# A change to a kernel

A Trainium2 kernel in raw Bass. Each change is traced through the code before it is run; then its result is given, and at the end why.

## The inputs

From the reference program:

~~~python
D_MODEL = 1024
BATCH = 1
SEQ = 256
DEPTH = 1
RET_HEADS = 4
RET_QK_DIM = 128
RET_V_DIM = 256
RET_CHUNK = 128
RET_QK_W = RET_HEADS * RET_QK_DIM
RET_V_W = RET_HEADS * RET_V_DIM
NA_HEADS = 8
NA_HEAD_DIM = 64
NA_W = NA_HEADS * NA_HEAD_DIM
GRID_W = 64
NA_WIN_ROWS = 8
NA_WIN_COLS = 16
NA_Q_BLOCK_COLS = 16
NA_K_BLOCK_COLS = 32
NA_REL_ROWS = 2 * NA_WIN_ROWS - 1
NA_REL_COLS = 2 * NA_WIN_COLS - 1
D_FF = 2816
RMS_EPS = 1e-6
ROPE_BASE = 10000.0
NEG_INF = -1e30
MIX_SPLITS = (RET_QK_W, RET_QK_W, RET_V_W, RET_V_W, NA_W, NA_W, NA_W, D_MODEL, D_MODEL)
MIX_IN_W = sum(MIX_SPLITS)
DEPTH_2 = 2
N_MIXERS = 2
N_A = (DEPTH_2 + 1) // 2
N_B = DEPTH_2 // 2
WIDTH = 3 * D_MODEL // 2
LRU_HEADS = 12
LRU_BLOCK = WIDTH // LRU_HEADS
CONV_A = 4
CONV_B = 3
LRU_C = 8.0
NORM_EPS = 1e-6
_drawn_inputs = setup_inputs
def setup_inputs(seed=0):
    out = dict(first_inputs(seed))
    for name, value in second_inputs(seed + 1).items():
        if name != "x":
            out[name + "_2"] = value
    return out
def setup_inputs(seed=0):
    import zlib
    import numpy as np
    out = dict(_drawn_inputs(seed))
    spreads = {}
    factors = {'na_rel_bias': 8.0,
     'ffn2_post_norm': 3.031,
     'norm_g_2': 3.491,
     'a_conv_b_2': 3.123,
     'a_gate_b_2': 8.0,
     'final_g_2': 2.836}
    for name, (base, spread) in spreads.items():
        noise = np.random.default_rng([zlib.crc32(name.encode()), seed]).standard_normal(out[name].shape)
        drawn = base * np.exp(spread * noise) if base else spread * noise
        out[name] = __import__('jax').numpy.asarray(drawn.astype(out[name].dtype))
    for name, factor in factors.items():
        out[name] = (out[name] * factor).astype(out[name].dtype)
    return out
~~~

## The kernel

This version passes the check below. Parts that the changes do not touch are left out, as marked.

~~~python
from contextlib import ExitStack
import numpy as np
import concourse.bass as bass
from concourse import mybir
F32 = mybir.dt.float32
F32R = mybir.dt.float32r
ALU = mybir.AluOpType
ACT = mybir.ActivationFunctionType
P = 128
S = 256
T = S // P
DM = 1024
KD = DM // P
FF = 2816
W2 = 1536
CH = W2 // P
RH, RQ, RV = 4, 128, 256
NH, ND = 8, 64
GW, GR = 64, S // 64
WIN = 16
QB, KB = 16, 32
NB = GW // QB
# ... lines 23 to 28 stand in the diff
UNIT = 512
GROUP = 4 * UNIT
RING = 6
STAGES = [("f1_in", 22), ("f1_out", 11), ("mix_in", 26), ("na_out", 2), ("ret_out", 4), ("mix_out", 4),
          ("f2_in", 22), ("f2_out", 11), ("a_in", 12), ("a_out", 6), ("b_in", 24), ("b_out", 6)]
# ... lines 34 to 46 stand in the diff
SPLIT_COUNTS = [("t0", 4), ("f1_in", 2), ("t1", 4), ("yret", 4), ("merged", 4), ("t2", 4),
                ("f2_in", 2), ("t3", 4), ("gate", 6), ("t4", 4), ("b_in", 12)]
FIRST_SPLIT = {name: sum(n for _, n in SPLIT_COUNTS[:i]) for i, (name, _) in enumerate(SPLIT_COUNTS)}
STRAIGHT, CHUNKS = 4, 18
CHUNKS_BEFORE = {"f1_in": 0, "f2_in": CHUNKS}
A_STRAIGHT, A_PAIRS = 4, 8
B_STRAIGHT, B_PAIRS = 4, 20
RELEASE = []
for _name, _n in STAGES:
    for _g in range(_n):
        if _name in CHUNKS_BEFORE and _g >= STRAIGHT:
            RELEASE.append(("chunk", CHUNKS_BEFORE[_name] + _g - STRAIGHT + 1))
        elif _name == "a_in" and _g >= A_STRAIGHT:
# ... lines 60 to 65 stand in the diff
            else:
                RELEASE.append(("acc", FIRST_ACC[_name] + (_g // 2 if _name.endswith("_in") else 0) + 1))
        else:
            RELEASE.append(("used", 1 + sum(kind == "used" for kind, _ in RELEASE)))
NORMS = [(0, False, 0.0, None), (1, True, 0.5, "f1_out"), (2, True, 1.0, "mix_out"), (3, True, 0.5, "f2_out"),
         (4, False, 1.0, "a_out"), (5, False, 1.0, "b_out")]
NEXT_GROUP = [FIRST_GROUP[name] for name in ("f1_in", "mix_in", "f2_in", "a_in", "b_in")] + [NG]
# ... lines 73 to 79 left out
def build(nc, weights, x_in, gains, ident_in, rot_in, colmask_in, dist_in, decay_in, lam_in, bias_in, gate_w_in,
          gate_b_in, conv_a_in, conv_ab_in, conv_b_in, out):
    with ExitStack() as ctx:
        base = nc.sbuf_base + (-nc.sbuf_base) % 32
        cursor = [base]
        def at(name, shape, dt, offset):
            return nc.alloc_sbuf_tensor_at(name, shape, dt, offset=offset)
# ... lines 87 to 92 left out
        def sem(name):
            return ctx.enter_context(nc.semaphore(name))
        w_lo = at("w_lo", [P, RING, GROUP], F32R, cursor[0])
        raw = sb("raw", [P, RING, GROUP])
        w_hi = sb("w_hi", [P, RING, GROUP], F32R)
        xT = sb("xT", [P, KD, 2, S], F32R)
# ... lines 99 to 103 left out
        ident, gain0 = ident_gain[:, 0:P], ident_gain[:, P:P + KD]
# ... lines 105 to 130 left out
        area = cursor[0] + (base - cursor[0]) % 1024
# ... lines 132 to 145 left out
        nqT = at("nqT", [P, UNITS, P], F32, area)
        nkT = at("nkT", [P, NH // 2, S], F32, area + 8192)
        nv = at("nv", [P, T, NH * ND], F32, area + 12288)
        yretT_hi = at("yretT_hi", [P, KD, S], F32R, area)
        yretT_lo = at("yretT_lo", [P, KD, S], F32R, area + 24576)
        rqT = at("rqT", [P, RH, S], F32, area + 16384)
        rkT = at("rkT", [P, RH, S], F32, area + 20480)
        m_ret = at("m_ret", [P, T, DM], F32, area + 16384)
        rv = at("rv", [P, T, RH * RV], F32, area + 24576)
        ynaT_hi = at("ynaT_hi", [P, NH // 2, S], F32R, area + 12288)
# ... lines 156 to 161 stand in the diff
        stage = at("stage", [P, T, 512], F32, area + 53248)
        rot_b = at("rot_b", [P, T, 512], F32, area + 57344)
        dist = at("dist", [P, 2, T, S], F32, temp_at + 4096)
        bias_raw = at("bias_raw", [P, 2, GR, KB], F32, area + 61440)
        bias_m = at("bias_m", [P, 2, GR, KB], F32, area + 62464)
# ... lines 167 to 186 left out
        acc = ctx.enter_context(nc.psum_tensor("acc", [P, T, 2, UNIT], F32))
        aux = ctx.enter_context(nc.psum_tensor("aux", [P, 4, UNIT], F32))
        landed = [sem(f"landed{i}") for i in range(RING)]
# ... lines 190 to 196 left out
        lo_done = sem("lo_done")
        group_used = sem("group_used")
        acc_full = [sem(f"acc_full{t}") for t in range(T)]
        acc_free_act = [sem(f"acc_free_act{t}") for t in range(T)]
        acc_free_dve = [sem(f"acc_free_dve{t}") for t in range(T)]
# ... lines 202 to 212 left out
        bank_full = sem("bank_full")
        bank_hi = sem("bank_hi")
        bank_free = sem("bank_free")
# ... lines 216 to 235 left out
        pad_set = sem("pad_set")
        rot_done = sem("rot_done")
        s_full = sem("s_full")
        s_reduced = sem("s_reduced")
        p_ready = sem("p_ready")
        pT_full = sem("pT_full")
# ... lines 242 to 247 stand in the diff
        ret_sq = sem("ret_sq")
        ret_std_s = sem("ret_std_s")
        y_ret_ready = sem("y_ret_ready")
        ret_acc_full = sem("ret_acc_full")
# ... lines 252 to 258 left out
        pair_full = sem("pair_full")
# ... lines 260 to 265 left out
        b_half_full = sem("b_half_full")
# ... lines 267 to 280 left out
        def wait_acc_free(pe, t, n):
            a = ACC_ORDER[:n].count("A")
            v = n - a
            if a:
                pe.wait_ge(acc_free_act[t], a)
            if v:
                pe.wait_ge(acc_free_dve[t], v)
        def act_frees(t, instruction):
            instruction.then_inc(acc_free_act[t], 1)
        def pair_bank(b):
            return acc[:, b % 4 // 2, b % 2]
        block = ctx.enter_context(nc.Block())
        @block.sync
        def _(sp):
            def load_x(t, h):
                part = slice(h * DM // 2, (h + 1) * DM // 2)
# ... lines 297 to 303 stand in the diff
                        sp.dma_start(nv_b[b][r * KB:(r + 1) * KB, :], nv[first:first + KB, r // 2, :])\
                            .then_inc(nv_spread, 16)
            sp.dma_start(ident_gain[:], ident_in).then_inc(ident_landed, 16)
            load_x(0, 0)
            sp.dma_start(raw[:, 0, 0:GROUP // 2], weights[0][:, 0:GROUP // 2]).then_inc(half_landed, 16)
            load_x(1, 0)
            sp.dma_start(raw[:, 0, GROUP // 2:], weights[0][:, GROUP // 2:]).then_inc(landed[0], 16)
            load_x(0, 1)
            load_x(1, 1)
            for g in range(1, RING):
# ... lines 314 to 323 stand in the diff
                part = slice(h * DM // 2, (h + 1) * DM // 2)
                sp.dma_start(out[0:P, part], tmp[:, 0, part]).then_inc(stored, 16)
            sp.wait_ge(last_out_dve, 1)
            sp.dma_start(out[P:2 * P, DM // 2:], tmp[:, 1, DM // 2:]).then_inc(stored, 16)
            sp.wait_ge(stored, 16 * 2 * T)
        @block.gpsimd
        def _(pool):
# ... lines 331 to 340 left out
            for dst, src in ((colmask, colmask_in), (conv_a, conv_a_in), (conv_ab, conv_ab_in),
                             (conv_b, conv_b_in), (gate_b, gate_b_in), (rot, rot_in)):
                pool.dma_start(dst[:], src).then_inc(consts_in, 16)
# ... lines 344 to 355 left out
            pool.wait_ge(bank_full, FIRST_FILL["t1"] + 4)
            pool.dma_start(dist[:], dist_in).then_inc(dist_in_s, 16)
            g.memset(nqT[64:128, :, 0:64], 0.0).then_inc(pad_set, 1)
            pool.wait_ge(pad_set, 1)
            g.memset(nqT[0:64, :, 64:128], 0.0).then_inc(pad_set, 1)
            pool.wait_ge(pad_set, 2)
            def mask_bias(s):
                pool.wait_ge(bias_in_s[s % 2], 16 * (s // 2 + 1))
                if s == 0:
                    pool.wait_ge(consts_in, 16 * 8)
                if s >= 2:
                    pool.wait_ge(s_reduced, s - 1)
                g.tensor_tensor(bias_m[:, s % 2], bias_raw[:, s % 2],
                                colmask[:, KINDS[s % NB]].unsqueeze(1).to_broadcast([P, GR, KB]), ALU.add).then_inc(bias_ready, 1)
                if s + 2 < UNITS:
                    load_bias(s + 2)
            mask_bias(0)
# ... lines 373 to 382 stand in the diff
            pool.wait_ge(x_ready, 2 * 2 + 1)
            pool.dma_start(gate_w[:], gate_w_in).then_inc(gate_w_in_s, 16)
            pool.wait_ge(xn_ready, 16)
            load_gains(4, None, 7)
            def input_gates(chunks):
                for ch in chunks:
                    pool.wait_ge(g_taken, ch + 1)
                    step(g.tensor_tensor(ri[:, ch, 1], ri[:, ch, 1], u[:, ch], ALU.mult))
                    g.tensor_tensor(ri[:, ch, 1], ri[:, ch, 1], u[:, ch], ALU.add).then_inc(iu_ready, 1)
# ... lines 392 to 395 left out
        def _(act):
# ... lines 397 to 399 left out
            def round_group(g):
                act.wait_ge(landed[g % RING], 16 * (g // RING + 1))
                a.activation(w_hi[:, g % RING], raw[:, g % RING], ACT.Copy).then_inc(hi_done, 1)
# ... lines 403 to 406 left out
            def take_hi(stage_name, n, dst, bank, source=None, scale=1.0):
                act.wait_ge(bank_full, FIRST_FILL[stage_name] + n + 1)
                a.activation(dst, source if source is not None else aux[:, bank], ACT.Copy, scale=scale)\
                    .then_inc(bank_hi, 1)
            def norm(n, post, factor, stage_name):
                def root(t, which):
                    c = which * 2 + t
                    scale = rstd0[:, t:t + 1] if n == 1 and which == 0 else 1.0
# ... lines 415 to 418 left out
                def first(t):
                    if post:
                        act.wait_ge(acc_full[t], FIRST_ACC[stage_name] + 1)
                        root(t, 0)
                def second(t):
                    if post:
                        act.wait_ge(x_ready, 2 * (n - 1) + t + 1)
                    else:
                        act.wait_ge(acc_free_dve[t], ACC_ORDER[:FIRST_ACC[stage_name] + 1].count("V"))
                    root(t, 1)
                def parts(t):
                    if n == 5:
                        return
                    for h in range(2):
                        take_hi(f"t{n}", 2 * t + h, xT_hi[:, 4 * h:4 * h + 4, t * P:(t + 1) * P], 2 * t + h,
                                source=aux[:, 2 * t + h].rearrange("p (c q) -> p c q", c=4))
# ... lines 435 to 486 left out
            def swiglu(which, normed):
                st = f"{which}_in"
                g0, c0, f0 = FIRST_GROUP[st], FIRST_ACC[st], FIRST_FILL[st]
# ... lines 490 to 501 left out
                def hidden_hi(j, par):
                    act.wait_ge(bank_full, f0 + 1 + j)
                    dst = hT_hi[:, bass.ds(2 * j, 2), :] if not isinstance(j, int) else hT_hi[:, 2 * j:2 * j + 2, :]
# ... lines 505 to 533 left out
                if g0 == 0:
                    act.wait_ge(rstd0_row_full, 1)
                    a.activation(rstd0_row[:], aux[:, 2, 0:S], ACT.Copy).then_inc(rstd0_row_ready, 1)
# ... lines 537 to 552 left out
            g0, c0 = FIRST_GROUP["mix_in"], FIRST_ACC["mix_in"]
            def exp_step(s):
                act.wait_ge(s_reduced, s + 1)
                if s >= 2:
                    act.wait_ge(pT_full, s - 1)
                a.activation(prob[:, s % 2], neg_s[:, s % 2], ACT.Exp, bias=neg_max[:, s:s + 1], scale=-1.0,
                             accum_out=prob_sum[:, s:s + 1]).then_inc(p_ready, 1)
            def pair_hi(p):
                act.wait_ge(o_full, NB * (p + 1))
                if p == 0:
                    act.wait_ge(nv_spread, 16 * NB * GR)
                for e in range(2):
                    i = a.activation(ynaT_hi[64 * e:64 * e + 64, p, :], aux[64 * e:64 * e + 64, 3, e * S:(e + 1) * S],
                                     ACT.Copy)
                i.then_inc(y_hi, 1)
            def ret_squares(h):
                act.wait_ge(bank_full, FIRST_FILL["rp"] + h + 1)
# ... lines 570 to 576 left out
                act.wait_ge(ret_sq, h + 1)
            for c in range(13):
                for t in range(T):
                    par = c % 2
                    slot = 2 * c + t
# ... lines 582 to 594 stand in the diff
                        i = a.activation(y_ret[:, t, (c - 7) * 512:(c - 6) * 512], source, ACT.Tanh, scale=0.5)
                        i.then_inc(gate_ready[t], 1)
                    elif c >= 9:
                        dst, col = (m_ret, c - 9) if c < 11 else (m_na, c - 11)
                        act_frees(t, a.activation(dst[:, t, col * 512:(col + 1) * 512], source, ACT.Tanh, scale=0.5))
                    if 3 <= slot < 3 + RH:
# ... lines 601 to 610 stand in the diff
                        a.activation(ret_std[:], ret_sumsq[:], ACT.Sqrt, bias=eps4[:], scale=4.0 / RV)\
                            .then_inc(ret_std_s, 1)
# ... lines 613 to 619 stand in the diff
            for t in range(T):
                for h in range(2):
                    take_hi("merged", 2 * t + h, xT_hi[:, 4 * h:4 * h + 4, t * P:(t + 1) * P], 2 * t + h,
                            source=aux[:, 2 * t + h].rearrange("p (c q) -> p c q", c=4), scale=0.5)
                if t == 0:
                    round_to(FIRST_GROUP["mix_out"] + 4)
# ... lines 626 to 629 left out
            g0, c0, f0 = FIRST_GROUP["a_in"], FIRST_ACC["a_in"], FIRST_FILL["a_in"]
            def conv_start(f):
                if f < A_STRAIGHT:
                    act.wait_ge(bank_full, f0 + f + 1)
                else:
                    act.wait_ge(pair_full, f - A_STRAIGHT + 1)
                source = aux[:, f % 2] if f < A_STRAIGHT else pair_bank(f - A_STRAIGHT)
                for k in range(2):
                    ch = 2 * f + k
                    a.activation(u[:, ch], source[:, k * S:(k + 1) * S], ACT.Identity,
                                 bias=conv_ab[:, ch:ch + 1], scale=conv_a[:, ch, 3:4]).then_inc(conv_head, 1)
            def gates_of(ch):
                act.wait_ge(g_full, ch + 1)
                for k in range(2):
                    i = a.activation(ri[:, ch, k], aux[:, 2 + ch % 2, k * S:(k + 1) * S],
                                     ACT.Tanh if k else ACT.Sigmoid, bias=gate_b[:, ch, k:k + 1],
                                     scale=0.5 if k else 1.0)
                    if k == 1:
                        i.then_inc(g_taken, 1)
            def exp_tanh(ch):
                act.wait_ge(g_taken, ch + 1)
                a.activation(av[:, ch], ri[:, ch, 0], ACT.Exp, scale=lrate[:, ch:ch + 1]).then_inc(et_ready, 1)
                a.activation(ri[:, ch, 0], ri[:, ch, 0], ACT.Tanh, scale=lrate_half[:, ch:ch + 1]).then_inc(et_ready, 1)
# ... lines 653 to 656 left out
            def root(m):
                act.wait_ge(et_ready, 8 * (m + 1))
                a.activation(ri[:, 4 * m:4 * m + 4, 0], ri[:, 4 * m:4 * m + 4, 0], ACT.Sqrt,
                             bias=zero[:], scale=-1.0).then_inc(mult_ready, 1)
            def stage_columns(c, t):
                act.wait_ge(acc_full[t], c0 + c + 1)
                act_frees(t, a.activation(a_stage[c][:, t], acc[:, t, c], ACT.Copy))
            def gate_tanh(p):
                act.wait_ge(pair_full, p + 3)
                a.activation(yg[p], pair_bank(p + 2), ACT.Tanh, scale=0.5).then_inc(gate_tanh_ready, 1)
# ... lines 667 to 723 left out
            g0, c0, f0 = FIRST_GROUP["b_in"], FIRST_ACC["b_in"], FIRST_FILL["b_in"]
# ... lines 725 to 730 left out
            def b_hi(j, par):
                act.wait_ge(b_y_ready, 1 + j)
                dst = yT_hi[:, j, :] if isinstance(j, int) else yT_hi[:, bass.ds(j, 1), :].rearrange("p a q -> p (a q)")
# ... lines 734 to 783 left out
        def _(dve):
# ... lines 785 to 975 left out
            g0, c0 = FIRST_GROUP["mix_in"], FIRST_ACC["mix_in"]
            def copy_fill(name, n, copies):
                dve.wait_ge(bank_full, FIRST_FILL[name] + n + 1)
                for k, (dst, src) in enumerate(copies):
                    i = v.tensor_copy(dst, src)
                i.then_inc(bank_free, 1)
            def heads_of(bank):
                return aux[:, bank].rearrange("p (c q) -> p c q", c=4)
            def rotate(t, par, n):
                source = acc[:, t, par].rearrange("p (h s i) -> p h s i", h=RH, s=2)
                turned = rot_b[:, t].rearrange("p (h s i) -> p h s i", h=RH, s=2)
                v.tensor_tensor(stage[:, t].rearrange("p (a i) -> p a i", a=2 * RH),
                                acc[:, t, par].rearrange("p (a i) -> p a i", a=2 * RH),
                                rot[:, t, 0:1].to_broadcast([P, 2 * RH, 64]), ALU.mult)
                v.tensor_tensor(turned[:, :, 0], source[:, :, 1], rot[:, t, 2:3].to_broadcast([P, RH, 64]), ALU.mult)
                i = v.tensor_tensor(turned[:, :, 1], source[:, :, 0], rot[:, t, 1:2].to_broadcast([P, RH, 64]),
                                    ALU.mult)
                i.then_inc(acc_free_dve[t], 1)
            for c in range(13):
                for t in range(T):
                    par, slot = c % 2, 2 * c + t
                    if 2 <= slot < 2 + RH:
                        dve.wait_ge(dist_in_s, 16)
                        for h in (slot - 2,):
                            step(v.tensor_scalar(decay[:, h], dist[:, 0], log_gamma[:, h:h + 1], None, ALU.mult))
                            v.scalar_tensor_tensor(decay[:, h].rearrange("p a q -> p (a q)"),
                                                   dist[:, 1].rearrange("p a q -> p (a q)"),
# ... lines 1003 to 1032 stand in the diff
                        v.scalar_tensor_tensor(part, part, 1.0, acc[:, t, par], ALU.add, ALU.mult)\
                            .then_inc(acc_free_dve[t], 1)
# ... lines 1035 to 1041 stand in the diff
                        h = slot - 12
                        dve.wait_ge(bank_full, FIRST_FILL["rs"] + h + 1)
                        if h == 0:
                            dve.wait_ge(decay_done, RH)
# ... lines 1046 to 1052 stand in the diff
                            dve.wait_ge(o_full, s - 2)
                        v.tensor_copy(probT[:, (s - 1) % 2], aux[:, 2, 0:P]).then_inc(pT_copied, 1)
                    if 0 <= s < UNITS:
                        dve.wait_ge(s_full, s + 1)
# ... lines 1057 to 1059 left out
                        v.tensor_tensor_reduce(out=neg_s[:, s % 2], in0=aux[:, 1, 0:P],
                                               in1=bias_m[:, s % 2].rearrange("p a q -> p (a q)"), scale=-1.0,
                                               scalar=3e38, op0=ALU.add, op1=ALU.min,
                                               accum_out=neg_max[:, s:s + 1]).then_inc(s_reduced, 1)
                    if 0 <= s - 2 < UNITS and (s - 2) % NB == NB - 1:
                        p = (s - 2) // NB
                        dve.wait_ge(y_hi, p + 1)
                        for e in range(2):
                            rows, cols = slice(64 * e, 64 * e + 64), slice(e * S, (e + 1) * S)
                            i = v.tensor_tensor(ynaT_lo[rows, p, :], aux[rows, 3, cols],
                                                ynaT_hi[rows, p, :].bitcast(F32), ALU.subtract)
                        i.then_inc(y_taken, 1)
                    if 18 <= slot < 22:
# ... lines 1073 to 1077 left out
                        i.then_inc(bank_free, 1)
                        if h == RH - 1:
                            dve.wait_ge(bank_free, FIRST_FILL["rp"] + RH)
                    if slot == 22:
                        dve.wait_ge(ret_std_s, 1)
                        step(v.reciprocal(ret_rstd[:], ret_std[:]))
                        for tt in range(T):
                            for h in range(RH):
                                part = y_ret[:, tt, h * RV:(h + 1) * RV]
                                i = v.tensor_scalar(part, part, ret_rstd[:, tt, h:h + 1], None, ALU.mult)
                            i.then_inc(y_ret_ready, 1)
                    if slot in (24, 25):
                        tt = slot - 24
                        cols = slice(tt * P, (tt + 1) * P)
# ... lines 1092 to 1098 stand in the diff
                dve.wait_ge(acc_free_act[t], ACC_ORDER[:FIRST_ACC["na_out"]].count("A"))
                v.scalar_tensor_tensor(m_na[:, t], m_na[:, t], 1.0, acc[:, t].rearrange("p h n -> p (h n)"),
                                       ALU.add, ALU.mult).then_inc(acc_free_dve[t], 1)
            for t in range(T):
                dve.wait_ge(acc_free_dve[t], ACC_ORDER[:FIRST_ACC["na_out"] + 1].count("V"))
                if t == 1:
                    low_to(FIRST_GROUP["mix_out"] + 2)
                dve.wait_ge(ret_acc_full, t + 1)
# ... lines 1107 to 1116 left out
                for h in range(2):
                    cols, chunks = slice(t * P, (t + 1) * P), slice(4 * h, 4 * h + 4)
                    take_lo("merged", 2 * t + h, xT_lo[:, chunks, cols], xT_hi[:, chunks, cols], heads_of(2 * t + h),
                            scale=0.5)
# ... lines 1121 to 1123 left out
            g0, c0, f0 = FIRST_GROUP["a_in"], FIRST_ACC["a_in"], FIRST_FILL["a_in"]
            def conv_rest(f):
                dve.wait_ge(conv_head, 2 * f + 2)
                source = aux[:, f % 2] if f < A_STRAIGHT else pair_bank(f - A_STRAIGHT)
# ... lines 1128 to 1134 left out
                i.then_inc(bank_free if f < A_STRAIGHT else pair_taken, 1)
# ... lines 1136 to 1211 left out
            g0, c0, f0, q0 = FIRST_GROUP["b_in"], FIRST_ACC["b_in"], FIRST_FILL["b_in"], FIRST_SPLIT["b_in"]
# ... lines 1213 to 1321 left out
        def _(pe):
# ... lines 1323 to 1469 left out
            def first_columns(n, st):
                run = norm_transposes(n)
                g0 = FIRST_GROUP[st]
                def operand(t):
                    return lambda half: wait_operand(FIRST_FILL[f"t{n}"] + 2 * t + half + 1)
                wait_acc_free(pe, 0, FIRST_ACC[st])
                column_tile(g0, 0, 0, operand(0))
                column_tile(g0 + 2, 1, 0, lambda half: run(1) if half else None)
                wait_acc_free(pe, 1, FIRST_ACC[st])
                column_tile(g0, 0, 1, operand(1))
                column_tile(g0 + 2, 1, 1)
            def swiglu(which, n):
                st = f"{which}_in"
                g0, c0, f0 = FIRST_GROUP[st], FIRST_ACC[st], FIRST_FILL[st]
# ... lines 1484 to 1486 left out
                def hidden_transposes(j, par):
                    for t in range(T):
                        pe.wait_ge(acc_free_dve[t], prods0 + 1 + j)
                    pe.wait_ge(bank_free, f0 if isinstance(j, int) and j < 2 else f0 - 1 + j)
# ... lines 1491 to 1494 left out
                    i.then_inc(bank_full, 1)
                c_before = CHUNKS_BEFORE[st]
                def chunk(c):
                    pe.wait_ge(lo_done, g0 + STRAIGHT + c + 1)
                    if c < 2:
                        pe.wait_ge(acc_free_dve[c], n_dve + 2)
# ... lines 1501 to 1503 left out
                    for half in range(2):
                        dst = acc[:, c % 2, half]
# ... lines 1506 to 1520 left out
                def wait_chunk(g):
                    if g < STRAIGHT // 2:
                        pe.wait_ge(bank_free, f0 + g + 1)
# ... lines 1524 to 1526 left out
                          lambda t: pe.wait_ge(up_summed, c_before + CHUNKS - 1 + t))
            swiglu("f1", 0)
            g0, c0 = FIRST_GROUP["mix_in"], FIRST_ACC["mix_in"]
            def transposes(bank, source, n_free):
                pe.wait_ge(bank_free, n_free)
# ... lines 1532 to 1549 stand in the diff
            def prob_transposes(s):
                pe.wait_ge(p_scaled, s + 1)
                if s:
                    pe.wait_ge(pT_copied, s)
                m.transpose(aux[:, 2, 0:P], prob[:, s % 2], ident[:]).then_inc(pT_full, 1)
            def attend(s):
                p, b = s // NB, s % NB
                pe.wait_ge(pT_copied, s + 1)
                if s == 0:
                    pe.wait_ge(nv_spread, 16 * NB * GR)
                elif b == 0:
                    pe.wait_ge(y_taken, p)
                tokens = aux[:, 3].rearrange("p (a c) -> p a c", c=GW)[:, :, b * QB:(b + 1) * QB]
# ... lines 1563 to 1579 stand in the diff
                    h = slot - 12
                    pe.wait_ge(bank_free, FIRST_FILL["rs"] + h)
                    for k in range(T):
                        i = m.matmul(aux[:, 0, k * S:(k + 1) * S], rkT[:, h, k * P:(k + 1) * P], rqT[:, h, :],
                                     start=True, stop=True)
                    i.then_inc(bank_full, 1)
                if 18 <= slot < 22:
                    h = slot - 18
                    pe.wait_ge(bank_free, FIRST_FILL["rp"] + h)
                    if h == 0:
                        for t in range(T):
                            pe.wait_ge(acc_free_act[t], ACC_ORDER[:c0 + 7].count("A"))
                    for t in range(T):
                        for k in range(T):
# ... lines 1594 to 1619 stand in the diff
                wait_acc_free(pe, t, FIRST_ACC["na_out"])
                if t == 0:
                    pe.wait_ge(y_taken, NH // 2)
                for n in range(2):
                    out_tile("na_out", n, t, ynaT_hi, ynaT_lo, NH // 2, acc_target, lambda t: (acc_full[t], 1))
            def aux_target(t, half):
                return aux[:, 2 * t + half]
            def merged_transposes(t):
                for h in range(2):
                    pe.wait_ge(merged_ready, 2 * t + h + 1)
                    bank = 2 * t + h
# ... lines 1631 to 1633 left out
                    i.then_inc(bank_full, 1)
            pe.wait_ge(bank_free, FIRST_FILL["yret"] + 4)
# ... lines 1636 to 1640 left out
            for t in range(T):
                wait_acc_free(pe, t, FIRST_ACC["mix_out"])
                for n in range(4):
                    pe.wait_ge(bank_free, FIRST_FILL["merged"] + 2 * t + n // 2 + 1)
                    out_tile("mix_out", n, t, xT_hi, xT_lo, KD, acc_target, lambda t: (acc_full[t], 1),
                             (lambda: norm_transposes(2)(0)) if t == 1 and n == 3 else None)
# ... lines 1647 to 1649 left out
            g0, c0, f0 = FIRST_GROUP["a_in"], FIRST_ACC["a_in"], FIRST_FILL["a_in"]
            n_act = ACC_ORDER[:c0].count("A")
            def staged_transposes(c):
                for t in range(T):
                    wait_acc_free(pe, t, c0 + c + 1)
                for f in (2 * c, 2 * c + 1):
                    pe.wait_ge(bank_free, f0 + max(0, f - 1))
# ... lines 1657 to 1661 left out
                    i.then_inc(bank_full, 1)
            def lru_gates(ch):
                if ch < 8:
                    pe.wait_ge(bank_free, f0 + ch // 2 + 1)
# ... lines 1666 to 1674 left out
            def pair_product(b, half):
                g = g0 + A_STRAIGHT + b
                if half == 0:
                    pe.wait_ge(lo_done, g + 1)
                    if b < 4:
                        pe.wait_ge(acc_free_act[b // 2], n_act + 1 + b % 2)
                    else:
                        pe.wait_ge(pair_taken, b - 3)
                dst, slot = pair_bank(b)[:, half * S:(half + 1) * S], g % RING
# ... lines 1684 to 1704 left out
            g0, c0, f0 = FIRST_GROUP["b_in"], FIRST_ACC["b_in"], FIRST_FILL["b_in"]
            n_dve = ACC_ORDER[:c0].count("V")
            def b_transposes(j, par):
                for t in range(T):
                    pe.wait_ge(acc_free_dve[t], n_dve + 1 + j)
                if isinstance(j, int) and j < 2:
                    pe.wait_ge(bank_free, f0)
# ... lines 1712 to 1717 left out
                i.then_inc(bank_full, 1)
            def b_pair(n):
                g = g0 + B_STRAIGHT + n
                pe.wait_ge(lo_done, g + 1)
                if n < 2:
                    pe.wait_ge(acc_free_dve[n], n_dve + 2)
                else:
                    pe.wait_ge(b_summed, n - 1)
                for half in range(2):
                    dst = acc[:, n % 2, half]
# ... lines 1728 to 1732 left out
                    i.then_inc(b_half_full, 1)
# ... lines 1734 to 1739 left out
            out_stage("b_out", yT_hi, yT_lo, CH, lambda n: pe.wait_ge(bank_free, f0 + 2 * n + 2),
                      free=lambda t: pe.wait_ge(b_summed, B_PAIRS - 1 + t))
def _stream(inputs):
    def columns(w, order):
        w = w.reshape(KD, P, -1)[:, :, order]
        w = w.reshape(2, 4, P, order.shape[0], UNIT).transpose(3, 0, 2, 1, 4)
        return w.reshape(-1, P, GROUP)
    def pairs(w, order):
        w = w.reshape(KD, P, -1)[:, :, order]
        return w.transpose(2, 1, 0, 3).reshape(-1, P, GROUP)
    def rows(w):
        return w.reshape(-1, 2, P, DM).transpose(0, 2, 1, 3).reshape(-1, P, GROUP)
    def blocks(parts, width, at):
        each = at[1] // width
        return np.array([[p * at[1] + b * width + i for p in parts for i in range(width)] for b in range(each)])
    ff = blocks((0, 1), 256, (0, FF))[:STRAIGHT // 2]
    ff_chunks = blocks((0, 1), P, (0, FF))[STRAIGHT:]
# ... lines 1757 to 1764 stand in the diff
    b_pairs = np.stack([blocks(parts, P, (0, W2)) for parts in ((1, 2), (3, 0))], axis=1)[B_STRAIGHT // 2:]
# ... lines 1766 to 1772 stand in the diff
def _bias_windows(rel):
    rows = rel[:, REL_R // 2 - (GR - 1):REL_R // 2 + GR]
    padded = np.pad(rows, ((0, 0), (0, 0), (GW - 1 - REL_C // 2, GW - 1 - REL_C // 2)))
    p, b, e, r, c, key_r, key_c = np.ix_(range(NH // 2), range(NB), range(2), range(GR), range(QB), range(GR), range(KB))
    windows = padded[2 * p + e, key_r - r + GR - 1, np.array(KEY0)[b] + key_c - (b * QB + c) + GW - 1]
    return windows.reshape(UNITS, P, GR, KB)
def _by_chunk(v):
    v = np.asarray(v)
    return np.moveaxis(v.reshape(v.shape[:-1] + (CH, P)), (-1, -2), (0, 1))
# ... lines 1782 to 1824 left out
~~~

## The check

Each version is built for the chip and then run in the instruction-level simulator with its race detector on. The run must end, and the outputs must be finite and agree with the reference within bounds. A version can fail by a data race, a semaphore race, a deadlock, NaN or inf, wrong values, a read of memory that it has not written, or a refusal by the build. The simulator fills memory that was never written with NaN and refuses most reads of bytes that still belong to an earlier tile. The race detector takes semaphore waits and drains, with what follows from them, as order. Queue order serves between TensorE's matmuls and transposes, except in the row-tile case below; on another engine it does not order a compute instruction's write after an earlier compute instruction's read, whatever the distance. It also counts as data races, when nothing orders them, two engines on one PSUM bank and 32-partition quadrant, reads included; two matmuls from different row tiles of one tiling mode into one bank and quadrant; and two Pool instructions in which different Q7 cores both read or both write the same 16 partitions, the cores being counted from each operand's start partition. A wait on an engine's compute instruction covers its earlier compute instructions. Most reads of SBUF or PSUM bytes last written under another tensor's name are refused, padding included.

## Change 1, to the kernel above

~~~diff
--- before.py
+++ after.py
@@ -23,6 +23,7 @@
 KEY0 = [min(max(b * QB - WIN // 2, 0), GW - KB) for b in range(NB)]
 KINDS = [0, 1, 1, 2]
 UNITS = NH // 2 * NB
+FIRST_UNIT = 7
 REL_R, REL_C = 15, 31
 EPS = 1e-6
 BIG = 1e30
@@ -34,13 +35,13 @@
 NG = sum(n for _, n in STAGES)
 FIRST_GROUP = {name: sum(n for _, n in STAGES[:i]) for i, (name, _) in enumerate(STAGES)}
 GROUPS = dict(STAGES)
-ACC_READERS = {"f1_in": "V" * 2, "f1_out": "V", "mix_in": "AAAVVAAVVAAAA", "na_out": "V", "mix_out": "V",
+ACC_READERS = {"f1_in": "V" * 2, "f1_out": "V", "mix_in": "AVVVVAAVVAAAA", "na_out": "V", "mix_out": "V",
                "f2_in": "V" * 2, "f2_out": "V", "a_in": "AA", "a_out": "V", "b_in": "V" * 2, "b_out": "V"}
 ACC_ORDER = "".join(ACC_READERS.values())
 FIRST_ACC = {}
 for _name in ACC_READERS:
     FIRST_ACC[_name] = sum(len(v) for k, v in ACC_READERS.items() if k in FIRST_ACC)
-FILL_COUNTS = [("t0", 4), ("f1_in", 2), ("t1", 4), ("nq", 2), ("nk", 2), ("rq", 2), ("rk", 2), ("rs", 4), ("rp", 4),
+FILL_COUNTS = [("t0", 4), ("f1_in", 2), ("t1", 4), ("rq", 2), ("rk", 2), ("rs", 4), ("rp", 4),
                ("yret", 4), ("merged", 4), ("t2", 4), ("f2_in", 2), ("t3", 4),
                ("a_in", 4), ("t4", 4), ("b_in", 12)]
 FIRST_FILL = {name: sum(n for _, n in FILL_COUNTS[:i]) for i, (name, _) in enumerate(FILL_COUNTS)}
@@ -60,6 +61,8 @@
             RELEASE.append(("pair", _g - A_STRAIGHT + 1))
         elif _name == "b_in" and _g >= B_STRAIGHT:
             RELEASE.append(("b_half", 2 * (_g - B_STRAIGHT + 1)))
+        elif _name == "mix_in" and _g in (4, 6):
+            RELEASE.append(("acc0", FIRST_ACC[_name] + _g // 2 + 1))
         elif _name.endswith("_in") and _g % 2 or _name.endswith("_out") and _g == _n - 1:
             if _name == "ret_out":
                 RELEASE.append(("ret", T))
@@ -156,6 +159,7 @@
         ynaT_lo = at("ynaT_lo", [P, NH // 2, S], F32R, temp_at + 4096)
         decay = at("decay", [P, RH, T, S], F32, area + 32768)
         m_na = at("m_na", [P, T, DM], F32, area + 32768)
+        nqk_part = at("nqk_part", [P, T, 2, S], F32, area + 40960)
         y_ret = at("y_ret", [P, T, RH * RV], F32, area + 40960)
         nv_b = [at(f"nv_b{b}", [P, NH * ND], F32, place)
                 for b, place in enumerate((area + 49152, area + 51200, area + 64512, temp_at + 2048))]
@@ -242,6 +246,7 @@
         pT_copied = sem("pT_copied")
         p_scaled = sem("p_scaled")
         nv_spread = sem("nv_spread")
+        nqk_copied = sem("nqk_copied")
         o_full = sem("o_full")
         y_hi = sem("y_hi")
         y_taken = sem("y_taken")
@@ -297,7 +302,7 @@
                 sp.dma_start(x[:, t, part], x_in[t * P:(t + 1) * P, part]).then_inc(x_landed[t][h], 16)
             def spread_nv():
                 for t in range(T):
-                    sp.wait_ge(acc_free_act[t], ACC_ORDER[:FIRST_ACC["mix_in"] + 3].count("A"))
+                    sp.wait_ge(acc_free_act[t], ACC_ORDER[:FIRST_ACC["mix_in"] + 1].count("A"))
                 for b in range(NB):
                     for r in range(GR):
                         first = r % 2 * GW + KEY0[b]
@@ -314,10 +319,10 @@
                 sp.dma_start(raw[:, g, :], weights[g]).then_inc(landed[g], 16)
             for g in range(RING, NG):
                 kind, n = RELEASE[g - RING]
-                sp.wait_ge({"used": group_used, "acc": acc_full[1], "ret": ret_acc_full, "pair": pair_full, "b_half": b_half_full,
+                sp.wait_ge({"used": group_used, "acc": acc_full[1], "acc0": acc_full[0], "ret": ret_acc_full, "pair": pair_full, "b_half": b_half_full,
                             "chunk": chunk_full}[kind], n)
                 sp.dma_start(raw[:, g % RING, :], weights[g]).then_inc(landed[g % RING], 16)
-                if g - RING == FIRST_GROUP["mix_in"] + 5:
+                if g - RING == FIRST_GROUP["mix_in"] + 1:
                     spread_nv()
             for h in range(2):
                 sp.wait_ge(xn_ready, 2 * 2 * 5 + h + 1)
@@ -373,10 +378,11 @@
             mask_bias(1)
             for n in range(2 * T):
                 t = n % T
-                pool.wait_ge(acc_free_dve[t], ACC_ORDER[:FIRST_ACC["mix_in"] + 4 + n // T].count("V"))
+                pool.wait_ge(acc_free_dve[t], ACC_ORDER[:FIRST_ACC["mix_in"] + (2, 5)[n // T]].count("V"))
                 g.tensor_tensor(stage[:, t], stage[:, t], rot_b[:, t], ALU.add).then_inc(rot_done, 1)
-                mask_bias(n + 2)
-            for s in range(2 * T + 2, UNITS):
+                if n:
+                    mask_bias(n + 1)
+            for s in range(2 * T + 1, UNITS):
                 mask_bias(s)
             pool.wait_ge(xn_ready, 12)
             load_gains(3, 5, 6)
@@ -582,13 +588,12 @@
                     round_to(g0 + 2 * c + 4 + t)
                     source = acc[:, t, par]
                     act.wait_ge(acc_full[t], c0 + c + 1)
-                    if c < 2:
-                        if c:
-                            act.wait_ge(bank_full, FIRST_FILL["nq"] + t + 1)
-                        i = a.activation(stage[:, t], source, ACT.Copy, scale=ND ** -0.5 if c == 0 else 1.0)
-                        act_frees(t, i)
-                    elif c == 2:
+                    if c == 0:
                         act_frees(t, a.activation(nv[:, t], source, ACT.Copy))
+                    elif c in (2, 3):
+                        for half in range(2):
+                            a.activation(nqk_part[:, t, half], acc[:, t, half, S:2 * S], ACT.Copy,
+                                         scale=ND ** -0.5 if c == 3 else 1.0).then_inc(nqk_copied, 1)
                     elif c in (5, 6):
                         act_frees(t, a.activation(rv[:, t, (c - 5) * 512:(c - 4) * 512], source, ACT.Copy))
                     elif c in (7, 8):
@@ -601,10 +606,11 @@
                         h = slot - 3
                         act.wait_ge(decay_arg, h + 1)
                         a.activation(decay[:, h], decay[:, h], ACT.Exp).then_inc(decay_done, 1)
-                    if 6 <= slot < 6 + 16:
-                        exp_step(slot - 6)
-                    if 8 <= slot < 24 and (slot - 8) % NB == NB - 1:
-                        pair_hi((slot - 8) // NB)
+                    if 0 <= slot - FIRST_UNIT < UNITS:
+                        exp_step(slot - FIRST_UNIT)
+                    n = slot - FIRST_UNIT - 2
+                    if 0 <= n < UNITS and n % NB == NB - 1:
+                        pair_hi(n // NB)
                     if 18 <= slot < 22:
                         ret_squares(slot - 18)
                     if slot == 22:
@@ -613,7 +619,7 @@
                     if slot in (24, 25):
                         tt = slot - 24
                         for h in range(2):
-                            bank = 0 if h == 0 else 3
+                            bank = h
                             take_hi("yret", 2 * tt + h, yretT_hi[:, 4 * h:4 * h + 4, tt * P:(tt + 1) * P], bank,
                                     source=aux[:, bank].rearrange("p (c q) -> p c q", c=4))
             round_to(FIRST_GROUP["mix_out"] + 1)
@@ -1003,30 +1009,39 @@
                                                    log_gamma[:, RH + h:RH + h + 1],
                                                    decay[:, h].rearrange("p a q -> p (a q)"), ALU.mult, ALU.add)\
                                 .then_inc(decay_arg, 1)
-                    if slot == 3:
-                        for tt in range(T):
-                            if tt == 0:
-                                dve.wait_ge(pad_set, 2)
-                            queries = aux[:, tt].rearrange("p (n q) -> p n q", n=UNITS)
-                            copy_fill("nq", tt, [(nqT[64 * e:64 * e + 64, :, 64 * e + 32 * tt:64 * e + 32 * tt + 32],
-                                                  queries[64 * e:64 * e + 64]) for e in range(2)])
-                    if slot == 5:
-                        for tt in range(T):
-                            copy_fill("nk", tt, [(nkT[:, :, tt * P:(tt + 1) * P], heads_of(tt))])
-                    n = slot - 7
+                    n = slot - FIRST_UNIT - 1
                     if 0 <= n < UNITS:
                         dve.wait_ge(p_ready, n + 1)
                         step(v.reciprocal(prob_rec[:, n:n + 1], prob_sum[:, n:n + 1]))
                         v.tensor_scalar(prob[:, n % 2], prob[:, n % 2], prob_rec[:, n:n + 1], None, ALU.mult)\
                             .then_inc(p_scaled, 1)
                     low_to(g0 + 2 * c + 4 + t)
-                    if c in (3, 4):
+                    if c in (1, 4):
                         dve.wait_ge(acc_full[t], c0 + c + 1)
-                        if c == 3:
-                            dve.wait_ge(bank_full, FIRST_FILL["nk"] + t + 1)
-                        else:
+                        if c == 4:
                             dve.wait_ge(bank_full, FIRST_FILL["rq"] + t + 1)
-                        rotate(t, par, T * (c - 3) + t)
+                        rotate(t, par, T * (c // 4) + t)
+                    if c == 2:
+                        if t == 0:
+                            dve.wait_ge(pad_set, 2)
+                        for half in range(2):
+                            p = 2 * t + half
+                            dve.wait_ge(nqk_copied, p + 1)
+                            queries = nqT[:, NB * p:NB * (p + 1)].rearrange("p b (e r c) -> p e r b c", e=2, r=GR)
+                            for e in range(2):
+                                rows = slice(64 * e, 64 * e + 64)
+                                i = v.tensor_tensor(queries[rows, e],
+                                                    acc[rows, t, half, 0:S].rearrange("p (r b c) -> p r b c", r=GR, b=NB),
+                                                    nqk_part[rows, t, half].rearrange("p (r b c) -> p r b c", r=GR, b=NB),
+                                                    ALU.add)
+                        i.then_inc(acc_free_dve[t], 1)
+                    if c == 3:
+                        for half in range(2):
+                            p = 2 * t + half
+                            dve.wait_ge(nqk_copied, 4 + p + 1)
+                            i = v.scalar_tensor_tensor(nkT[:, p], acc[:, t, half, 0:S], ND ** -0.5,
+                                                       nqk_part[:, t, half], ALU.mult, ALU.add)
+                        i.then_inc(acc_free_dve[t], 1)
                     if c in (7, 8):
                         dve.wait_ge(gate_ready[t], 2 + c - 6)
                         part = y_ret[:, t, (c - 7) * 512:(c - 6) * 512]
@@ -1035,7 +1050,7 @@
                         if c == 8 and t == 1:
                             for tt in range(T):
                                 dve.wait_ge(acc_free_dve[tt], ACC_ORDER[:c0 + c + 1].count("V"))
-                    if 8 <= slot < 12:
+                    if slot in (6, 7, 10, 11):
                         name, dst = ("rq", rqT) if slot < 10 else ("rk", rkT)
                         copy_fill(name, t, [(dst[:, :, t * P:(t + 1) * P], heads_of(0))])
                     if 12 <= slot < 16:
@@ -1046,7 +1061,7 @@
                         flat = decay[:, h].rearrange("p a q -> p (a q)")
                         v.scalar_tensor_tensor(flat, aux[:, 0], RQ ** -0.5, flat, ALU.mult, ALU.mult)\
                             .then_inc(bank_free, 1)
-                    s = slot - 6
+                    s = slot - FIRST_UNIT
                     if 0 <= s - 1 < UNITS:
                         dve.wait_ge(pT_full, s)
                         if s - 1 >= 2:
@@ -1092,7 +1107,7 @@
                         for h in range(2):
                             chunks = slice(4 * h, 4 * h + 4)
                             take_lo("yret", 2 * tt + h, yretT_lo[:, chunks, cols], yretT_hi[:, chunks, cols],
-                                    heads_of(0 if h == 0 else 3))
+                                    heads_of(h))
             low_to(FIRST_GROUP["ret_out"] + 4)
             for t in range(T):
                 dve.wait_ge(acc_full[t], FIRST_ACC["na_out"] + 1)
@@ -1532,18 +1547,25 @@
                 for c in range(4):
                     i = m.transpose(aux[:, bank, c * P:(c + 1) * P], source[:, c * P:(c + 1) * P], ident[:])
                 i.then_inc(bank_full, 1)
-            def query_transposes(t):
-                pe.wait_ge(bank_free, FIRST_FILL["nq"])
-                bank = aux[:, t].rearrange("p (h b r c) -> p h r b c", h=NH // 2, b=NB, r=2)
-                for p in range(NH // 2):
-                    i = m.transpose(bank[:, p], stage[:, t, p * P:(p + 1) * P], ident[:])
-                i.then_inc(bank_full, 1)
+            def pair_group(c, t):
+                g = g0 + 2 * c + t
+                pe.wait_ge(lo_done, g + 1)
+                for half in range(2):
+                    dst = acc[:, t, half]
+                    for k in range(KD):
+                        w = slice(2 * P * k + P * half, 2 * P * k + P * (half + 1))
+                        m.matmul(dst, w_hi[:, g % RING, w], xT[:, k].rearrange("p a q -> p (a q)"),
+                                 start=k == 0, stop=False)
+                        i = m.matmul(dst[:, 0:S], w_lo[:, g % RING, w], xT[:, k, 0], start=False, stop=k == KD - 1)
+                i.then_inc(acc_full[t], 1)
             def scores(s):
                 p, b = s // NB, s % NB
                 if s:
                     pe.wait_ge(s_reduced, s)
                 else:
-                    pe.wait_ge(bank_free, FIRST_FILL["nk"] + 2)
+                    pe.wait_ge(acc_free_dve[0], ACC_ORDER[:c0 + 4].count("V"))
+                if s == NB * 2:
+                    pe.wait_ge(acc_free_dve[1], ACC_ORDER[:c0 + 4].count("V"))
                 keys = nkT[:, p].rearrange("p (r c) -> p r c", r=GR)[:, :, KEY0[b]:KEY0[b] + KB]
                 m.matmul(aux[:, 1, 0:P].rearrange("p (r c) -> p r c", r=GR), nqT[:, s], keys,
                          start=True, stop=True).then_inc(s_full, 1)
@@ -1563,17 +1585,9 @@
                 m.matmul(tokens, nv_b[b][:, p * P:(p + 1) * P], probT[:, s % 2].rearrange("p (a c) -> p a c", c=QB),
                          start=True, stop=True).then_inc(o_full, 1)
             def extras(slot):
-                if slot == 3:
-                    for t in range(T):
-                        pe.wait_ge(acc_free_act[t], 1)
-                        query_transposes(t)
-                if slot == 4:
-                    for t in range(T):
-                        pe.wait_ge(acc_free_act[t], 2)
-                        transposes(t, stage[:, t], FIRST_FILL["nk"])
-                if 8 <= slot < 12:
+                if slot in (6, 7, 10, 11):
                     t = slot % 2
-                    n = slot - 8
+                    n = slot - 6 if slot < 10 else slot - 8
                     pe.wait_ge(rot_done, n + 1)
                     transposes(0, stage[:, t], FIRST_FILL["rq"] + n)
                 if 12 <= slot < 16:
@@ -1594,26 +1608,28 @@
                             i = m.matmul(aux[:, 0, t * RV:(t + 1) * RV], decay[:, h, k, t * P:(t + 1) * P],
                                          rv[:, k, h * RV:(h + 1) * RV], start=k == 0, stop=k == T - 1)
                     i.then_inc(bank_full, 1)
-                s = slot - 6
+                s = slot - FIRST_UNIT
                 if 0 <= s < 16:
                     scores(s)
                 if 0 <= s - 1 < 16:
                     prob_transposes(s - 1)
                 if 0 <= s - 2 < 16:
                     attend(s - 2)
-                if slot == 24:
-                    pe.wait_ge(y_taken, NH // 2)
                 if slot in (24, 25):
                     t = slot - 24
                     pe.wait_ge(y_ret_ready, t + 1)
                     for h in range(2):
-                        transposes(0 if h == 0 else 3, y_ret[:, t, h * 512:(h + 1) * 512],
+                        transposes(h, y_ret[:, t, h * 512:(h + 1) * 512],
                                    FIRST_FILL["yret"] + 2 * t)
             first_columns(1, "mix_in")
-            extras(3)
-            for c in range(2, 13):
+            for c in (2, 3):
                 for t in range(T):
-                    wait_acc_free(pe, t, c0 + c - 1)
+                    wait_acc_free(pe, t, c0 + c)
+                    pair_group(c, t)
+                    extras(2 * c + t)
+            for c in range(4, 13):
+                for t in range(T):
+                    wait_acc_free(pe, t, c0 + max(c - 1, 4))
                     column_tile(g0 + 2 * c, c % 2, t)
                     extras(2 * c + t)
             for t in range(T):
@@ -1757,8 +1773,9 @@
     mix_starts = {"rq": 0, "rk": 512, "rv": 1024, "rg": 2048, "nq": 3072, "nk": 3584, "nv": 4096,
                   "gr": 4608, "gn": 5632}
     mix = np.array([np.arange(mix_starts[n] + 512 * c, mix_starts[n] + 512 * (c + 1))
-                    for n, c in (("nq", 0), ("nk", 0), ("nv", 0), ("rq", 0), ("rk", 0), ("rv", 0), ("rv", 1),
+                    for n, c in (("nv", 0), ("rq", 0), ("rk", 0), ("rv", 0), ("rv", 1),
                                  ("rg", 0), ("rg", 1), ("gr", 0), ("gr", 1), ("gn", 0), ("gn", 1))])
+    nqk = np.arange(mix_starts["nq"], mix_starts["nv"]).reshape(4, 2 * P)
     a_cols = np.array([np.arange(W2 + 512 * c, W2 + 512 * (c + 1)) for c in range(2)])
     a_pairs = np.concatenate([np.arange(W2 + 1024, 2 * W2), np.arange(W2)]).reshape(A_PAIRS, 2 * P)
     b_cols = blocks((0, 1, 3, 2), P, (0, W2))[:B_STRAIGHT // 2]
@@ -1766,7 +1783,8 @@
     b_pairs = b_pairs.reshape(B_PAIRS, 2 * P)
     a = {k: np.asarray(v) for k, v in inputs.items()}
     return np.concatenate([
-        columns(a["ffn1_w_in"][0], ff), pairs(a["ffn1_w_in"][0], ff_chunks), rows(a["ffn1_w_out"][0]), columns(a["w_mix_in"][0], mix),
+        columns(a["ffn1_w_in"][0], ff), pairs(a["ffn1_w_in"][0], ff_chunks), rows(a["ffn1_w_out"][0]), columns(a["w_mix_in"][0], mix[:2]),
+        pairs(a["w_mix_in"][0], nqk), columns(a["w_mix_in"][0], mix[2:]),
         rows(a["w_na_out"][0]), rows(a["w_ret_out"][0]), rows(a["w_mix_out"][0]),
         columns(a["ffn2_w_in"][0], ff), pairs(a["ffn2_w_in"][0], ff_chunks), rows(a["ffn2_w_out"][0]), columns(a["a_w_in_2"][0], a_cols), pairs(a["a_w_in_2"][0], a_pairs),
         rows(a["a_w_out_2"][0]), columns(a["b_w_in_2"][0], b_cols), pairs(a["b_w_in_2"][0], b_pairs), rows(a["b_w_out_2"][0])])
~~~

### Trace

1. Hunks in order.
- `FIRST_UNIT = 7`: attention units move one slot later.
- `ACC_READERS["mix_in"]` becomes "AVVVVAAVVAAAA"; fills nq and nk go.
- `RELEASE`: mix groups 4 and 6 use "acc0", meaning `acc_full[0]`.
- New SBUF view `nqk_part` at area+40960; new semaphore `nqk_copied`.
- `spread_nv` fires at g-RING = first+1 and waits for one A.
- Pool: rotation waits use prefixes 2 and 5; `mask_bias` is renumbered.
- ACT: nv at c=0, parts at c=2,3; yret banks become 0,1.
- DVE: rotates at c=1,4; queries at c=2, keys at c=3; rq/rk copies at slots 6,7,10,11.
- PE: `pair_group`, new waits in `scores`, transposes at 6,7,10,11, yret in banks 0,1, loop split.
- `_stream`: group order nv, rq, four pair groups, rk, rv and the rest.

2. Does the stream match the consumer? Columns(mix[:2]) gives groups g0..g0+3, pairs gives g0+4..g0+7, and mix[2:] starts with rk at g0+8, which is c=4. `nqk` has 1024 columns reshaped (4, 256). Group c=2,t holds nq columns 256t..256t+255; c=3,t holds nk. `pairs` lays out [P, KD, 256], and `2 * P * k + P * half` selects pair p=2t+half. The total stays 4+4+18 = 26.

3. Is the pair product complete? The first matmul covers 512 columns, w_hi by (x_hi, x_lo); the second adds w_lo by x_hi to columns 0:256. `start` is true only at k=0 on the full-bank matmul, so no later clear drops a sum. Both T halves of xT are read: `column_tile(g0, 0, 1, operand(1))` already waited for bank_free at t1+4. The moving width is 512 and the output is one bank, both legal.

4. Values. Queries are acc[0:S] + part at scale 1. Keys are acc*ND^-0.5 + part*ND^-0.5. The old scale sat on the queries; one factor still applies. Query token is r*64+b*16+c with r=4, b=4, c=16; the destination column is e*64+r*16+c in unit 4p+b. The old code wrote 64e+32tt+16r'+c, the same place. The operand keeps three free dimensions, and only one input is in PSUM.

5. Does `nqk_part` collide? It takes 2*2*256*4 = 4096 bytes, 40960..45056. decay ends at 40960 and nv_b[0] begins at 49152; in the mix stage only y_ret shares it. ACT writes y_ret at c=7 after acc_full c0+8, long after PE waited for the c=3 V releases. For c=3 rewriting c=2's part, `wait_acc_free(pe, t, c0 + c)` with c=3 demands the c=2 DVE increment, and ACT follows acc_full c0+4. Ordered.

6. Two readers on one bank? At c=2,t=0 ACT reads acc[:,0,0,S:] and then acc[:,0,1,S:]. DVE waits `nqk_copied` 1 for half 0 and 2 for half 1; t=1 uses 3,4; c=3 uses 5..8. DVE enters a bank only after ACT has left it. PE's rewrite waits for DVE's last increment, which carries ACT's reads by transitivity.

7. Acc reuse. c=2 takes both banks and waits for prefix c0+2. c=4 waits for c0+4. c=5 uses max(4,4)=4, which frees bank 1 of c=3. c=6 waits for c0+5, so c=4 is freed. c=12 waits for c0+11. ACT frees c=0,5,6,9..12; DVE frees 1,2,3,4,7,8, matching the string.

8. Weight ring. Group 4 is read only by pair_group(2,0), closed by acc_full[0] ≥ c0+3; group 5 by acc_full[1] ≥ c0+3; 6 and 7 by c0+4. The "used" count skips 4 and 6, and `pair_group` does not raise `group_used`. Group g0+10 needs PE slot 4 and is first consumed at slot 7, by ACT's `round_to`; no cycle. The body of `column_tile` is left out.

9. The SP stall: after DMA g0+7, SP waits for ACT slots 0 and 1. These need PE groups up to g0+3 and rounding to about g0+5, all issued. Released. Are the nv_b places free this early? Both nv frees follow the t1 fills and all f1 matmuls; whoever uses temp_at+2048 besides is in unprinted lines.

10. Stage. Rotate c=1 writes stage at DVE slot 2. Pool n=0,1 wait for the V prefix c0+2, then rot_done 1,2. PE slots 6,7 transpose into bank 0 with bank_free at rq and rq+1, and DVE copies in the same slots. Rotate c=4,t waits for bank_full rq+t+1 before overwriting. Pool n=2,3 wait for prefix c0+5; PE slots 10,11 use n=2,3. `rot` is now read at slot 2; its wait is not printed, though the mask wait on consts follows pad_set, so it was not supplied by the removed nq/nk waits. The decay block, which already needs log_gamma, comes before the rotate at that slot.

11. Mask sequence: 0,1, then n=1,2,3 give 2,3,4, then 5..15. mask_bias(3) sits before rotation n=3 and wants s_reduced 2, from DVE slot 8. rot_done 4 is wanted at PE slot 11. mask_bias(2) before n=2 wants s_reduced 1, from DVE slot 7, whose score needs only rot_done 2. No cycle.

12. Scores. s=0 waits for acc_free_dve[0] through c=3; DVE order places both t of queries and keys of pairs 0,1 before that increment. s=8 waits for index 1, covering pairs 2,3. The pads come through DVE's `pad_set` 2 wait at c=2. nqT and nkT are thus written before being read.

13. Pipeline at units: slot 7 scores 0, slot 8 p_scaled 1 precedes DVE's acc wait, slot 9 attend(0). Middle: slot 12 attend(3), pair_hi(0), y_taken 1; slot 13 attend(4) waits for it. Last: slot 22 score 15, slot 23 transpose 15, slot 24 attend(15), pair_hi(3), y_taken 4. ACT does pair_hi(3) before yret's take_hi, and PE attends before the yret transposes, so nothing crosses.

14. The y_taken wait at slot 24 is removed. yret now uses bank 1, whose last reader is DVE at slot 22, before its y_ret_ready increment; PE waits on that. Bank 3 is next written in the ret_out targets, after `pe.wait_ge(y_taken, NH // 2)` at na_out. t=1 transposes wait for yret+2, which covers both banks. ACT and DVE both read bank h.

15. Weighing. Values, counts and orders close on printed lines, except where steps 8, 9 and 10 met unprinted ones. The riskiest new access is ACT's c=3 overwrite of `nqk_part`, closed by `wait_acc_free(pe, t, c0 + c)`. The residual risk is the earlier nv spread and rot read against unprinted lines. The forecast is that the version passes.

Verdict before the run: it passes the check (chance of passing: 86 in 100).

### Result

The version passed the check. It also gave the right result on a Trainium2 chip.

## Why change 1 passed

A near version deadlocked:

~~~text
DeadlockException: Deadlock detected!
simulate(): machine quiescent with 10 timeline(s) still parked — deadlock:
  Core 0: DVE waits for PE, PE waits for PL, PL waits for DVE.
  Core 0: DVE is stuck at I-2308 (TensorCopy, kernel.py:985): bank_full (Sem135) is 11 and must be >= 12. PE I-4848 (Matmult, kernel.py:1547) would add 1, but comes 4 instructions after I-4844, where PE is stuck; 38 more instructions would add to it.
  Core 0: PE is stuck at I-4844 (EventSemaphore, just before kernel.py:1547): rot_done (Sem163) is 1 and must be >= 2. PL I-514 (TensorTensor, kernel.py:382) would add 1, but comes 2 instructions after I-510, where PL is stuck; 2 more instructions would add to it.
[cut]
~~~

From that version to this one:

~~~diff
--- before.py
+++ after.py
@@ -381,6 +381,7 @@
                 pool.wait_ge(acc_free_dve[t], ACC_ORDER[:FIRST_ACC["mix_in"] + (2, 5)[n // T]].count("V"))
                 g.tensor_tensor(stage[:, t], stage[:, t], rot_b[:, t], ALU.add).then_inc(rot_done, 1)
-                mask_bias(n + 2)
-            for s in range(2 * T + 2, UNITS):
+                if n:
+                    mask_bias(n + 1)
+            for s in range(2 * T + 1, UNITS):
                 mask_bias(s)
             pool.wait_ge(xn_ready, 12)
~~~

The fragile place is the Pool queue around the second rotation. The PE's transpose at slot 7 waits for `rot_done` 2, in `extras`, ahead of `scores(0)`. `mask_bias(2)` waits for `s_reduced` 1, which DVE gives only at slot 7, after `copy_fill` for rq and after that score.

In the near version `mask_bias(n + 2)` ran `mask_bias(2)` right after n=0. The message shows the ring. PL is parked at I-510, two instructions before I-514, the next `g.tensor_tensor(stage...)`. PE is parked with `rot_done` 1 of 2. DVE is parked with `bank_full` 11 of 12: `FIRST_FILL["rq"]` is 10, so this is the second rq copy. The message names only the engine that PL waits for, DVE, but the code leaves one candidate for I-510: DVE at slot 7 is past the c=1 rotates that n=1 waits for, so it is the `s_reduced` wait of `mask_bias(2)`.

`if n: mask_bias(n + 1)` keeps n=0 free of a mask, so `rot_done` 2 comes before any wait on `s_reduced`. Later masks lag enough. `mask_bias(2)` precedes n=2 and needs slot 7, while PE wants `rot_done` 3 at slot 10. `mask_bias(3)` precedes n=3 and needs `s_reduced` 2 from slot 8, while PE wants `rot_done` 4 at slot 11. The second range starts at 5, so no mask is lost.

The rule comes from the code's waits on in-order queues; the message confirms it.

The trace in hindsight. The forecast was right. Step 11 decided it: it placed `mask_bias(2)` before n=2 and noted that its score "needs only rot_done 2", the exact edge the near version turned into a ring; step 10 supplied the PE slots. Step 8 left the body of `column_tile` unseen, step 9 left the earlier users of the early `nv_b` places open, and step 10 inferred the supply of `rot` without its printed wait. The pass settles these for the simulator's check, and the chip run gave the right result.

To carry over. When work is moved earlier on one engine while a helper queue interleaves it with other work, list each wait in that queue ahead of the moved item and check that its increment does not sit behind the moved item's own consumer.
